# A change to a kernel

A Trainium2 kernel in raw Bass. Each change is traced through the code before it is run; then its result is given, and at the end why.

## The inputs

From the reference program:

~~~python
D_MODEL = 1024
BATCH = 1
SEQ = 256
DEPTH = 1
BRANCH_W = D_MODEL // 2
POOL_WINDOWS = (2, 4, 8, 16)
N_POOL_GROUPS = len(POOL_WINDOWS)
POOL_GROUP_W = BRANCH_W // N_POOL_GROUPS
DILATED_GROUPS = ((128, 1), (512, 4), (2048, 16))
N_ATT_GROUPS = len(DILATED_GROUPS)
HEAD_DIM = 64
HEADS_PER_GROUP = BRANCH_W // HEAD_DIM
N_ATT_HEADS = N_ATT_GROUPS * HEADS_PER_GROUP
QKV_W = N_ATT_HEADS * HEAD_DIM
Q_BLOCK = 128
NUM_BUCKETS = 32
MAX_DISTANCE = 1024
IN_W = 2 * BRANCH_W + 3 * QKV_W + BRANCH_W + 2 * D_MODEL
RMS_EPS = 1e-6
NEG_INF = -1e30
DEPTH_2 = 2
N_MIXERS = 2
N_CONV_LAYERS = (DEPTH_2 + N_MIXERS - 1) // N_MIXERS
N_ATTN_LAYERS = DEPTH_2 // N_MIXERS
CONV_WIDTH = 3
N_HEADS = 16
N_KV_HEADS = 4
HEAD_DIM_2 = D_MODEL // N_HEADS
GROUP = N_HEADS // N_KV_HEADS
WINDOW = 128
BLOCK = 128
NEG_INF_2 = -1e30
N_BUCKETS = 32
MAX_DISTANCE_2 = 128
PEER_HEADS = 8
N_KEYS = 128
N_EXPERTS = N_KEYS * N_KEYS
PEER_TOPK = 16
QUERY_DIM = 256
SUB_DIM = QUERY_DIM // 2
def setup_inputs(seed=0):
    out = dict(first_inputs(seed))
    for name, value in second_inputs(seed + 1).items():
        if name != "x":
            out[name + "_2"] = value
    return out
def setup_inputs(seed=0):
    import zlib
    import numpy as np
    out = dict(_drawn_inputs(seed))
    spreads = {}
    factors = {'b_gate': 8.0,
     'attn_norm_g_2': 8.0,
     'attn_sink_2': 8.0,
     'rel_bias_2': 8.0,
     'ffn_norm_g_2': 8.0,
     'peer_w_q_2': 3.716,
     'peer_subkeys_2': 3.732,
     'peer_u_2': 4.127,
     'peer_v_2': 3.7,
     'final_norm_g_2': 2.873}
    for name, (base, spread) in spreads.items():
        noise = np.random.default_rng([zlib.crc32(name.encode()), seed]).standard_normal(out[name].shape)
        drawn = base * np.exp(spread * noise) if base else spread * noise
        out[name] = __import__('jax').numpy.asarray(drawn.astype(out[name].dtype))
    for name, factor in factors.items():
        out[name] = (out[name] * factor).astype(out[name].dtype)
    return out
~~~

## The kernel

This version passes the check below. Parts that the changes do not touch are left out, as marked.

~~~python
from contextlib import ExitStack
import numpy as np
import concourse.bass as bass
from concourse import mybir
F32 = mybir.dt.float32
U32 = mybir.dt.uint32
ALU = mybir.AluOpType
ACT = mybir.ActivationFunctionType
AX_X = mybir.AxisListType.X
P = 128
SEQ = 256
D = 1024
TILES = SEQ // P
KC = D // P
# ... lines 15 to 17 left out
LOWEST = -3e38
GUESS = float(0x5f3759df)
NEWTON = (-0.7162417485413143, 0.7348672461377994, -0.7937005259840998)
BRANCH = 512
A_IN, A_GATE, Q1, K1, V1, B_GATE, G_LOG = 0, 512, 1024, 2560, 4096, 5632, 6144
GROUPS = ((128, 1), (512, 4), (2048, 16))
NG = len(GROUPS)
HEADS1 = 8
HD = 64
POOL_GROUPS = 4
REL = 512
CLASSES = 4
CLASS = SEQ // CLASSES
ROWS1 = REL + 2 * 2 * CLASS
REACH = SEQ + 2
ATT1 = SEQ + 2 * CLASS
PAIRS1 = HEADS1 // 2
HEADS2 = 16
WINDOW2 = 128
PEER_HEADS = 8
NKEYS = 128
TOPK = 16
EXPERTS = NKEYS * NKEYS
UNITS = PEER_HEADS * TILES
GROUP = 2
RING = 8
RING_GROUPS = RING // GROUP
UNIT_GROUPS = TOPK // GROUP
PF_NORM, PF_CONV, PF_ATT, PF_POOL, PF_BG, PF_CW = 0, 8, 16, 24, 28, 44
PF_ALL = 68
C_ID, C_INV, C_IOTA = 0, 128, 1152
C_ALL = 1168
FILLS = ([3] * 4 + [1] * 9, [3] * 4 + [1] * 11, [3] * 4 + [1] + [2] * 2 + [1] * 6)
QUERY_FILLS = (((0, 10), (1, 11), (2, 10)), ((0, 12), (2, 12), (1, 14)))
FREED_BY = {(0, 10): ("queries", 6), (1, 11): ("queries", 7), (2, 10): ("queries", 8),
            (0, 11): ("q2", 3), (2, 11): ("q2", 4), (1, 12): ("kv2", 4)}
KV_FILL, Q_FILLS, OUT_FILL = (1, 12), ((0, 11), (2, 11)), (1, 13)
# ... lines 55 to 68 stand in the diff
def done_value(b, use):
    return sum(1 for u in range(use + 1) if (b, u) not in FREED_BY)
def step(norm, tile):
    return NORMS.index((norm, tile)) + 1
def buckets(rel, far):
    n = np.abs(rel)
    nf = np.maximum(n, 1).astype(np.float32)
    large = 8 + (np.log(nf / np.float32(8)) / np.float32(np.log(far / 8)) * np.float32(8)).astype(np.int32)
    return np.where(rel > 0, 16, 0) + np.where(n < 8, n, np.minimum(large, 15))
def bucket_table():
    rel = (SEQ - 1) - np.arange(REL)
    inside = np.abs(rel) < SEQ
    rows = []
    for n, (window, dil) in enumerate(GROUPS):
        apart = CLASSES * ((CLASS - 1) - np.arange(2 * CLASS)) if n else rel
        rows.append(np.where((np.abs(apart) < SEQ) & (apart % dil == 0) & (np.abs(apart) <= window // 2), buckets(apart, 1024), 32))
    rows.append(np.where(inside & (np.abs(rel) <= WINDOW2), buckets(-rel, 128), 32))
    return (np.arange(33)[:, None] == np.concatenate(rows)[None, :]).astype(np.float32)
def constants():
    c = np.zeros((P, C_ALL), np.float32)
    c[:, C_ID:C_ID + P] = np.eye(P)
    pos = np.arange(SEQ)
    for g in range(POOL_GROUPS):
        half = 1 << g
        count = np.minimum(pos + half - 1, SEQ - 1) - np.maximum(pos - half, 0) + 1
        c[:, C_INV + g * SEQ:C_INV + (g + 1) * SEQ] = np.float32(1) / count.astype(np.float32)
    c[:, C_IOTA:C_IOTA + TOPK] = np.arange(TOPK)
    return c
def build(nc, A, out):
    with ExitStack() as ctx:
        def sb(name, shape, dt=F32):
            return ctx.enter_context(nc.sbuf_tensor(name, shape, dt))
        def sem(name):
            return ctx.enter_context(nc.semaphore(name))
        bias_rows1 = nc.dram_tensor("bias_rows1", [HEADS1, ROWS1], F32)
        bias_rows2 = nc.dram_tensor("bias_rows2", [HEADS2, REL], F32)
        ps = [ctx.enter_context(nc.psum_tensor(f"ps{i}", [P, 1024], F32)) for i in range(4)]
        psA, psB, psC, psD = ps
        wbuf = sb("wbuf", [P, 3, KC, 512])
        x = sb("x", [P, TILES, D])
        xn = sb("xn", [P, TILES, D])
        hT = sb("hT", [P, KC, SEQ])
# ... lines 111 to 118 left out
        rinv = sb("rinv", [P, TILES])
# ... lines 120 to 124 left out
        def at(first, *shape):
            n = int(np.prod(shape))
            v = arena[:, first:first + n]
# ... lines 128 to 133 left out
        hT4 = at(6144, KC, TILES, 3 * CLASS)
# ... lines 135 to 159 left out
        merged = at(2048, KC, SEQ)
# ... lines 161 to 164 left out
        cT = at(7688, KC, SEQ)
# ... lines 166 to 168 left out
        w4 = at(18464, KC, 512)
        scores = at(24320, TILES, 2 * PEER_HEADS, NKEYS)
# ... lines 171 to 189 left out
        wo2 = (at(4112, KC, 512), at(8208, KC, 512))
        w1 = at(24320, KC, 256)
        qT = at(18464, KC, SEQ)
# ... lines 193 to 251 left out
        kv2_done = sem("kv2_done")
# ... lines 253 to 287 left out
        def cols(w, first, n):
            return w.rearrange("(k p) c -> p k c", p=P)[:, :, first:first + n]
        TURNED_TO = ((psA, psB), (psC, psD), (psD, psB), (psC, psD), (psA, psB))
        def bank1(u):
            return ps[2 + u // 2][:, (u % 2) * 512:(u % 2 + 1) * 512]
        def bank2(n, a):
            return (psB, psC)[n % 2][:, a * 512:(a + 1) * 512]
        def part_views(layer, part):
# ... lines 296 to 300 left out
            else:
                products, keyed = psC[:, buf * 512:(buf + 1) * 512], psD[:, buf * 512:(buf + 1) * 512]
            return (products.rearrange("p (m t) -> p m t", m=4)[:, half], pqT[:, buf, half],
                    keyed.rearrange("p (m n) -> p m n", m=4)[:, half], scores[:, t, 4 * c + half.start:4 * c + half.stop])
        def tile_columns(n, t):
            return TURNED_TO[n][t][:].rearrange("p (c t) -> p c t", c=KC)
        block = ctx.enter_context(nc.Block())
        @block.sync
        def _(sp):
# ... lines 310 to 313 left out
            def load_heads(i, b, first):
                sp.wait_ge(chunk_done[b], ONE + i)
                for g in range(NG):
                    at_col = i * P + first + g * 512
# ... lines 318 to 324 left out
            for i in range(1, PAIRS1):
                for b, first in enumerate((Q1, K1, V1)):
                    load_heads(i, b, first)
            def load(b, use, src):
                if (b, use - 1) in FREED_BY:
                    reader, count = FREED_BY[b, use - 1]
                    sp.wait_ge({"queries": queries_done, "q2": q2_done, "kv2": kv2_done}[reader], count)
# ... lines 332 to 361 left out
            sp.wait_ge(ring_free, RING_GROUPS + UNITS * UNIT_GROUPS)
# ... lines 363 to 380 left out
            for t in range(TILES):
                sp.wait_ge(xn_done, step(6, t))
                sp.dma_start(out[t * P:(t + 1) * P], xn[:, t]).then_inc(out_stored, 16)
            sp.wait_ge(out_stored, 16 * TILES)
        @block.gpsimd
        def _(pool):
# ... lines 387 to 411 left out
            def gathers(layer):
# ... lines 413 to 417 left out
                for unit in range(UNITS * layer, UNITS * (layer + 1)):
                    pool.wait_ge(expert_ready, unit + 1)
                    for g in range(UNIT_GROUPS):
                        pool.wait_ge(ring_free, unit * UNIT_GROUPS + g + 1)
# ... lines 422 to 429 left out
            pool.wait_ge(ring_free, RING_GROUPS + UNITS * UNIT_GROUPS)
# ... lines 431 to 433 left out
        def _(act):
            def norm(k, t):
                nc.scalar.activation(xn[:, t], x[:, t], ACT.Square, accum_out=sumsq[:, t:t + 1]).then_inc(sumsq_done, 1)
# ... lines 437 to 445 left out
            for t in range(TILES):
                act.wait_ge(x_loaded[t], 16)
                norm(0, t)
# ... lines 449 to 452 left out
            nc.scalar.activation(row1[0:HEADS1, :], psC[0:HEADS1, 0:ROWS1], ACT.Copy).then_inc(rows_copied, 1)
# ... lines 454 to 480 left out
            for n, (b, src, dst) in enumerate(((1, psB, sig_a), (2, psC, sig_b))):
                act.wait_ge(chunk_done[b], ONE + 5)
                nc.scalar.activation(dst, src[:], ACT.Sigmoid).then_inc(sig_done, 1)
            for j in range(2):
                act.wait_ge(merged_done, j) if j else act.wait_ge(gates_done, 2)
                for n, (b, src, dst) in ((1, (1, psB, sig_b)), (0, (0, psA, sig_a))):
                    act.wait_ge(chunk_done[b], ONE + 6 + j)
                    for m in range(4):
                        bias = pf[:, PF_BG + 8 * n + 4 * j + m:PF_BG + 8 * n + 4 * j + m + 1]
                        last = nc.scalar.activation(dst[:, m * SEQ:(m + 1) * SEQ], src[:, m * SEQ:(m + 1) * SEQ],
                                                    ACT.Sigmoid, bias=bias)
                    last.then_inc(merge_sig, 1)
            for t in range(TILES):
                act.wait_ge(x_added, t + 1)
                norm(1, t)
                act.wait_ge(xn_done, step(1, t))
                norm(2, t)
# ... lines 498 to 510 left out
                if q > 1:
                    act.wait_ge(keys_done, q - 1)
                nc.scalar.activation(turned, products, ACT.Copy).then_inc(pq_copied, 1)
            def scores_out(layer, part):
                q = NPARTS * layer + part
                _, _, keyed, kept = part_views(layer, part)
                act.wait_ge(keys_done, q + 1)
                nc.scalar.activation(kept, keyed, ACT.Copy).then_inc(scores_ready, 1)
            def keys_out(t):
                to = slice(t * P, (t + 1) * P)
                act.wait_ge(kv2_done, 2 * t + 1)
                nc.scalar.activation(kT2[:, :, to], psA[:, 0:2 * P].rearrange("p (c t) -> p c t", c=2), ACT.Copy).then_inc(k2_copied, 1)
            def values_out(t):
                act.wait_ge(kv2_done, 2 * t + 2)
                nc.scalar.activation(v2[:, t], psA[:, 512:768], ACT.Copy).then_inc(v2_copied, 1)
            def peer(layer):
                base = UNITS * layer
                def mix(unit, g):
                    n = unit * UNIT_GROUPS + g
                    b, e0 = unit % 2, g * GROUP
                    act.wait_ge(dots_done, n + 1)
                    nc.scalar.activation(act_e[:, b, e0:e0 + GROUP], dot[:, b, e0:e0 + GROUP], ACT.Gelu).then_inc(gelu_done, 1)
                    act.wait_ge(gelu_done, n + 1)
                    if g == 0:
                        act.wait_ge(gate_ready, unit + 1)
                    for e in range(e0, e0 + GROUP):
                        last = nc.scalar.activation(coef[:, b, e:e + 1], act_e[:, b, e:e + 1], ACT.Copy, scale=gate[:, b, e:e + 1])
                    last.then_inc(coef_done, 1)
                    act.wait_ge(coef_done, n + 1)
                    act.wait_ge(ring_free, n + 1)
                    for e in range(e0, e0 + GROUP):
                        nc.scalar.activation(diag[:, e % RING], ident, ACT.Copy, scale=coef[:, b, e:e + 1]).then_inc(diag_done, 1)
                for n in range(UNITS * UNIT_GROUPS):
                    v, g = n // UNIT_GROUPS, n % UNIT_GROUPS
                    mix(base + v, g)
                    for out, when in ((queries_out, QUERIES_OUT_AT), (scores_out, SCORES_OUT_AT)):
                        if n in when and (layer or when[n] > 2):
                            out(layer, when[n])
                    if g == 5 and v < UNITS - 1:
                        softmax_exp(base + v + 1)
                    if n == NORM_AT:
                        act.wait_ge(x_added, (4, 8)[layer])
                        norm(3 + 2 * layer, 1)
                    if n == TURNED_ACT_AT:
                        turned_out((2, 4)[layer], 1, None)
                    if v == PEER_HEADS and g == 6:
                        act.wait_ge(x_added, (5, 9)[layer])
                        norm((4, 6)[layer], 0)
                    if layer == 0 and n == TURNED2_AT:
                        turned_out(3, 0, PF_ATT)
                    if layer == 0 and n == KV2_OUT_AT:
                        keys_out(0)
                        values_out(0)
                if layer == 0:
                    nc.scalar.activation(small[:, 60:61], ident[:, 0:1], ACT.Exp)
                act.wait_ge(x_added, (6, 10)[layer])
                norm((4, 6)[layer], 1)
            act.wait_ge(x_added, 3)
            norm(3, 0)
            turned_out(2, 0, None)
            for part in range(2):
                queries_out(0, part)
                scores_out(0, part)
            softmax_exp(0)
            queries_out(0, 2)
            scores_out(0, 2)
            peer(0)
            turned_out(3, 1, PF_ATT)
            keys_out(1)
            def attend(t):
                def copy_probs(n):
                    act.wait_ge(probT2_done, n + 1)
                    if n > 1:
                        act.wait_ge(av2_done, n - 1)
                    nc.scalar.activation(probT2[:, n % 2], psD[:, 0:512], ACT.Copy).then_inc(probT2_copied, 1)
                def exp(n, a):
                    at_col = 2 * (n % 4) + a
                    act.wait_ge(max2_done, 2 * n + a + 1)
                    nc.scalar.activation(prob2[:, n % 3, a], prob2[:, n % 3, a], ACT.Exp, scale=-1.0,
                                         bias=small[:, 16 + at_col:17 + at_col],
                                         accum_out=small[:, 24 + at_col:25 + at_col]).then_inc(exp2_done, 1)
                for p in range(8 + 2):
                    if p >= 2:
                        copy_probs(8 * t + p - 2)
                    if t == 0 and p == 2:
                        values_out(1)
# ... lines 597 to 601 left out
            norm(5, 0)
# ... lines 603 to 610 left out
        def _(pe):
            mm = nc.tensor.matmul
            def turn(n, t, src):
                for c in range(KC):
# ... lines 615 to 619 left out
            def tile_product(dst, b, m, t):
                for k in range(KC):
                    last = mm(dst[:, m * SEQ + t * P:m * SEQ + (t + 1) * P], wbuf[:, b, k, m * P:(m + 1) * P],
                              hT[:, k, t * P:(t + 1) * P], start=(k == 0), stop=(k == KC - 1))
                return last
            def mixer(n, t, j, src, halves=None):
                b, use = MIXER_FILLS[n][j]
                pe.wait_ge(w_landed[b], landed_value(b, use))
                for k in range(KC):
                    if halves is not None and k in (0, KC // 2):
                        pe.wait_ge(halves, 1 if k == 0 else 2)
                    last = mm(ps[t][:, j * 512:(j + 1) * 512], src[:, k, t * P:(t + 1) * P], wbuf[:, b, k],
                              start=(k == 0), stop=(k == KC - 1))
# ... lines 633 to 636 left out
            def columns(dst, b, use, src=hT, k0=0, k1=KC, count=True):
                pe.wait_ge(w_landed[b], landed_value(b, use))
                for m in range(4):
                    for k in range(k0, k1):
                        last = mm(dst[:, m * SEQ:(m + 1) * SEQ], wbuf[:, b, k, m * P:(m + 1) * P], src[:, k - k0],
# ... lines 642 to 645 left out
            for t in range(TILES):
                pe.wait_ge(xn_done, step(0, t))
                turn(0, t, xn)
            for t in range(TILES):
                turned_in(0, t)
            def project(dst, b, i):
                pe.wait_ge(w_landed[b], i * 48 + 48)
                for g in range(NG):
                    for k in range(KC):
                        last = mm(dst[:, g * SEQ:(g + 1) * SEQ], wbuf[:, b, k, g * P:(g + 1) * P], hT[:, k],
                                  start=(k == 0), stop=(k == KC - 1))
                last.then_inc(chunk_done[b], 1)
            def project_values(i):
# ... lines 659 to 661 left out
                for t in range(TILES):
                    for first, cols_of in ((0, slice(0, 2 * P)), (CLASS, slice(2 * P, 3 * P))):
                        for k in range(KC):
                            last = mm(psB[:, t * 512 + cols_of.start:t * 512 + cols_of.stop], hT4[:, k, t, first:first + P],
                                      wbuf[:, 2, k, cols_of], start=(k == 0), stop=(k == KC - 1))
# ... lines 667 to 711 left out
            def bias_rows():
                pe.wait_ge(rb_loaded, 32)
                pe.wait_ge(const_loaded, 32)
                mm(psC[0:HEADS1, 0:REL], rb[0:33, 0:HEADS1], bucket[0:33, 0:REL], start=True, stop=True)
                for n in (1, 2):
                    mm(psC[0:HEADS1, REL + (n - 1) * 2 * CLASS:REL + n * 2 * CLASS], rb[0:33, 8 * n:8 * n + HEADS1],
# ... lines 718 to 745 left out
            columns(psC, 2, 4)
# ... lines 747 to 755 left out
            for j in range(2):
# ... lines 757 to 768 left out
                columns(psC, 2, 5 + j, src=yaT, k0=0, k1=4, count=False)
# ... lines 770 to 774 left out
            def conv_columns(b, dst, t, ms):
                pe.wait_ge(w_landed[b], landed_value(b, 8))
                for m in ms:
                    last = tile_product(dst, b, m, t)
                return last
            pe.wait_ge(xn_done, step(2, 0))
            turn(1, 0, xn)
# ... lines 782 to 786 left out
            turn(1, 1, xn)
# ... lines 788 to 791 left out
            columns(psC, 2, 7)
            columns(psD, 1, 9)
            pe.wait_ge(conv_done, 1)
            columns(psC, 2, 8)
# ... lines 796 to 806 left out
                pe.wait_ge(w4_landed, (16, 48)[layer])
                return w4
            def queries(layer, part, m):
                c, t = PARTS[part]
                q = NPARTS * layer + part
                w = query_weights(layer, part)
                products, _, _, _ = part_views(layer, part)
                first, count = (2 * part, 2) if part < 2 else (0, 4)
                if m == first and q > 1:
                    pe.wait_ge(pq_copied, q - 1)
                for k in range(KC):
                    last = mm(products[:, m - first], w[:, k, m * P:(m + 1) * P], hT[:, k, t * P:(t + 1) * P],
                              start=(k == 0), stop=(k == KC - 1))
                return last, m == first + count - 1
            def keys(layer, part):
                c, t = PARTS[part]
                q = NPARTS * layer + part
                _, turned, keyed, _ = part_views(layer, part)
                first, count = (2 * part, 2) if part < 2 else (0, 4)
                pe.wait_ge(pq_copied, q + 1)
                if q > 1:
                    pe.wait_ge(scores_ready, q if part == 1 else q - 1)
                elif q:
                    pe.wait_ge(scores_ready, q)
                pe.wait_ge(subk_loaded, 16 * (layer + 1))
                for m in range(count):
                    last = mm(keyed[:, m], turned[:, m], subk[:, 4 * c + first + m], start=True, stop=True)
                last.then_inc(keys_done, 1)
            def clear(t):
                pe.wait_ge(zeros_ready, 1)
                for j in range(2):
                    mm(ps[t][:, j * 512:(j + 1) * 512], zeros, xn[:, 0, 0:512], start=True, stop=False, skip_group_check=True)
            def tile_keys(t, c):
                b = KV_FILL[0]
                last = None
                for k in range(KC):
                    last = mm(psA[:, c * P:(c + 1) * P], wbuf[:, b, k, c * P:(c + 1) * P], hT[:, k, t * P:(t + 1) * P],
# ... lines 844 to 854 stand in the diff
                for k in range(KC):
                    last = mm(dst[:, j * P:(j + 1) * P], wbuf[:, b, k, j * P:(j + 1) * P], hT[:, k, t * P:(t + 1) * P], start=(k == 0), stop=(k == KC - 1))
                if j == 3:
                    last.then_inc(q2_done, 1)
            def out_step(t, j, p):
                if t == 0:
                    w = wo2[j]
                else:
                    w = (wbuf[:, OUT_FILL[0]], w4)[j]
                return mm(ps[t][:, j * 512:(j + 1) * 512], hT[:, p, t * P:(t + 1) * P], w[:, p], start=(p == 0), stop=(p == KC - 1),
                          skip_group_check=True)
            def attend(t):
                def scores_of(n):
                    p = n % 8
                    if n > 1:
                        pe.wait_ge(max2_done, 2 * (n - 1))
                    for a in range(2):
                        rows = slice(a * HD, (a + 1) * HD)
                        last = mm(bank2(n, a)[:, 0:SEQ], qT[rows, p, t * P:(t + 1) * P], kT2[rows, p // 4], start=True, stop=True,
                                  skip_group_check=True)
                    last.then_inc(sc2_done, 1)
                def turn_probs(n):
                    pe.wait_ge(norm2_done, n + 1)
                    if n:
                        pe.wait_ge(probT2_copied, n)
                    for m in range(4):
                        last = nc.tensor.transpose(psD[:, m * P:(m + 1) * P],
                                                   prob2[:, n % 3, m // 2, m % 2 * P:(m % 2 + 1) * P], ident)
                    last.then_inc(probT2_done, 1)
                def times_v(n):
                    pe.wait_ge(probT2_copied, n + 1)
                    if n:
                        pe.wait_ge(att2_copied, n)
                    for a in range(2):
                        kv = 2 * (n % 8 // 4) + a
                        for kt in range(2):
                            last = mm(psD[a * HD:(a + 1) * HD, 512:512 + P], v2[:, kt, kv * HD:(kv + 1) * HD],
# ... lines 892 to 894 left out
                for p in range(8 + 4):
                    n = 8 * t + p
                    if p < 8:
                        scores_of(n)
                    if t == 0 and p == 1:
                        tile_values(1)
                    if 0 <= p - 2 < 8:
                        turn_probs(n - 2)
                    if p == 3:
                        pe.wait_ge(v2_copied, 2)
                    if 0 <= p - 3 < 8:
                        times_v(n - 3)
                    if t == 0 and p >= 4:
                        pe.wait_ge(att2_copied, p - 3)
                        if p == 4:
                            pe.wait_ge(wo2_landed, 32)
                        out_step(0, 0, p - 4)
                        last = out_step(0, 1, p - 4)
                        if p == 11:
                            last.then_inc(mixer_out, 1)
            def peer(layer):
                base = UNITS * layer
                def weighted(unit, t, g):
                    n = unit * UNIT_GROUPS + g
                    for e in range(g * GROUP, (g + 1) * GROUP):
                        pe.wait_ge(diag_done, unit * TOPK + e + 1)
                        for s in range(2):
                            last = mm(ps[t][:, s * 512:(s + 1) * 512], diag[:, e % RING],
                                      ring[:, e % RING, D + s * 512:D + (s + 1) * 512],
                                      start=False, stop=False, skip_group_check=True)
                    last.then_inc(ring_free, 1)
                for n in range(UNITS * UNIT_GROUPS):
                    v, g = n // UNIT_GROUPS, n % UNIT_GROUPS
                    weighted(base + v, v // PEER_HEADS, g)
                    if n in QUERY_AT and (layer or QUERY_AT[n][0] > 2):
                        if QUERY_AT[n] == (5, 0):
                            turned_in((2, 4)[layer], 1)
# ... lines 932 to 940 stand in the diff
                            pe.wait_ge(w4_landed, 32)
                        out_step(1, j, first)
                        last = out_step(1, j, first + 1)
                        if first == 6:
                            last.then_inc(out2_done if j else chunk_done[OUT_FILL[0]], 1)
                    if n == TURN_AT:
                        pe.wait_ge(x_added, (4, 8)[layer])
                        pe.wait_ge(xn_done, step(3 + 2 * layer, 1))
                        turn((2, 4)[layer], 1, xn)
                    if n == CLEAR_AT:
                        turned_in((2, 4)[layer], 1)
                        clear(1)
                    if layer == 0:
# ... lines 954 to 970 stand in the diff
                    last.then_inc(queries_done, 1)
            mixer(1, 0, 0, cT, conv_done)
            mixer(1, 0, 1, cT, conv_done)
            mixer(1, 1, 0, cT)
            pe.wait_ge(x_added, 3)
            pe.wait_ge(xn_done, step(3, 0))
            turn(2, 0, xn)
            turned_in(2, 0)
            query_part(0, 0, 0)
            query_part(0, 0, 1)
            keys(0, 0)
            mixer(1, 1, 1, cT)
            query_part(0, 1, 2)
            query_part(0, 1, 3)
            clear(0)
            keys(0, 1)
            for m in range(4):
                query_part(0, 2, m)
            keys(0, 2)
            peer(0)
            for j in (2, 3):
                tile_queries(psC[:, 512:1024], 0, 1, j)
            pe.wait_ge(xn_done, step(4, 1))
            turn(3, 1, xn)
            turned_in(3, 1)
            pe.wait_ge(v2_copied, 1)
            tile_keys(1, 0)
            tile_keys(1, 1)
            pe.wait_ge(edges_zero, 1)
            pe.wait_ge(q2_copied, 2)
            pe.wait_ge(k2_copied, 2)
            attend(0)
            pe.wait_ge(probT2_copied, 8)
            for j in range(3):
                tile_queries(psD[:, 0:512], 1, 0, j)
            pe.wait_ge(x_added, 7)
            pe.wait_ge(xn_done, step(5, 0))
            turn(4, 0, xn)
            tile_queries(psD[:, 0:512], 1, 0, 3)
            turned_in(4, 0)
            query_part(1, 0, 0)
            query_part(1, 0, 1)
            keys(1, 0)
            for j in range(4):
                tile_queries(psD[:, 512:1024], 1, 1, j)
            query_part(1, 1, 2)
            query_part(1, 1, 3)
            keys(1, 1)
            pe.wait_ge(q2_copied, 4)
            attend(1)
            pe.wait_ge(att2_copied, 16)
            pe.wait_ge(scores_ready, NPARTS + 2)
            clear(0)
            peer(1)
        @block.vector
        def _(dve):
            class Chain:
                first, n = 0, 0
                def link(self, ins):
                    self.n += 1
                    ins.then_inc(dve_step, 1)
                    dve.wait_ge(dve_step, self.first + self.n)
                def loop(self, i, per):
                    self.before, self.first, self.n, self.per = self.first + self.n, i * per + (self.first + self.n), 0, per
                def end(self, times):
                    assert self.n == self.per, self.n
                    self.first, self.n = self.before + times * self.per, 0
            chain = Chain()
            link = chain.link
            def norm(k, t, gains, dst):
                dve.wait_ge(sumsq_done, step(k, t))
                m, y, z = meansq[:, t:t + 1], root[:, t:t + 1], rinv[:, t:t + 1]
                link(nc.vector.tensor_scalar(m, sumsq[:, t:t + 1], 1.0 / D, EPS, ALU.mult, ALU.add))
                link(nc.vector.tensor_scalar(y.bitcast(U32), m.bitcast(U32), 1, None, ALU.logical_shift_right))
                link(nc.vector.tensor_scalar(y.bitcast(U32), y.bitcast(U32), -1.0, GUESS, ALU.mult, ALU.add))
                link(nc.vector.tensor_scalar(y, y, NEWTON[0], None, ALU.mult))
                for n, scaled in enumerate(NEWTON):
                    to = z if n == len(NEWTON) - 1 else y
                    link(nc.vector.scalar_tensor_tensor(out=z, in0=y, scalar=m, in1=y, op0=ALU.mult, op1=ALU.mult))
                    link(nc.vector.scalar_tensor_tensor(out=to, in0=z, scalar=-3.0 * scaled * scaled, in1=y, op0=ALU.add, op1=ALU.mult))
                if gains is None:
                    nc.vector.tensor_scalar(dst[:, t], x[:, t], z, None, ALU.mult).then_inc(xn_done, 1)
                else:
                    dve.wait_ge(gain_loaded, 16 * gains)
                    nc.vector.scalar_tensor_tensor(out=dst[:, t], in0=x[:, t], scalar=z, in1=gain_row[:],
                                                   op0=ALU.mult, op1=ALU.mult).then_inc(xn_done, 1)
            def turned_out(n, t, gain):
                dve.wait_ge(tile_turned, 2 * n + t + 1)
                src, to = tile_columns(n, t), slice(t * P, (t + 1) * P)
                if gain is None:
                    last = nc.vector.tensor_copy(hT[:, 4:8, to], src[:, 4:8])
                else:
                    for c in range(4, 8):
                        last = nc.vector.tensor_scalar(hT[:, c, to], src[:, c], pf[:, gain + c:gain + c + 1], None, ALU.mult)
                last.then_inc(tile_turned_dve, 1)
            def residual(n, t):
                if t == 0:
                    dve.wait_ge(mixer_out, n + 1)
                elif n < 2:
                    for b, use in MIXER_FILLS[n]:
                        dve.wait_ge(chunk_done[b], ONE + use + 1)
                else:
                    dve.wait_ge(chunk_done[OUT_FILL[0]], ONE + done_value(*OUT_FILL))
                    dve.wait_ge(out2_done, 1)
                nc.vector.tensor_tensor(x[:, t], ps[t][:], x[:, t], ALU.add).then_inc(x_added, 1)
            for t in range(TILES):
                norm(0, t, None, xn)
            dve.wait_ge(param_loaded, 16)
            for t in range(TILES):
                turned_out(0, t, PF_NORM)
            dve.wait_ge(tile_turned_act, 2)
            dve.wait_ge(tile_turned_dve, 2)
            classes = by_class(hT)
            for t in range(TILES):
                nc.vector.tensor_copy(hT4[:, :, t, 0:P].rearrange("p k (r a) -> p k r a", r=2), classes[:, :, 2 * t:2 * t + 2])
                last = nc.vector.tensor_copy(hT4[:, :, t, P:3 * CLASS], classes[:, :, 2 * t])
            last.then_inc(hT4_done, 1)
            dve.wait_ge(hank0_loaded, 32)
            for t in range(TILES):
                back = by_class(hank0[:, :, 2 * t:2 * t + SEQ][:, :, ::-1])
                nc.vector.tensor_copy(bias1[:, t, :, 0:SEQ].rearrange("p h (r a) -> p h r a", r=CLASSES), back)
            dve.wait_ge(hank4_loaded, 64)
            for t in range(TILES):
                last = nc.vector.tensor_copy(bias1[:, t, :, SEQ:ATT1].rearrange("p h (j a) -> p h j a", j=2), hank4[:, :, :, ::-1])
            link(last)
            def row_max(i, u):
# ... lines 1097 to 1132 left out
            def window(dst, src, g, lo, hi, shift):
                left = 1 if shift == 0 else shift
                link(nc.vector.tensor_tensor(dst[:, g:4, PAD + lo:PAD + hi], src[:, g:4, PAD + lo - left:PAD + hi - left],
# ... lines 1136 to 1148 left out
            nc.vector.tensor_tensor(gate_b, psC[:], sig_b, ALU.mult).then_inc(gates_done, 1)
# ... lines 1150 to 1160 left out
            for j in range(2):
                dve.wait_ge(merge_sig, 2 * j + 2)
                dve.wait_ge(chunk_done[2], ONE + 6 + j)
                nc.vector.tensor_tensor(prod_a, psC[:], sig_a, ALU.mult)
# ... lines 1165 to 1168 left out
            for t in range(TILES):
                residual(0, t)
                norm(1, t, 1, x)
                dve.wait_ge(xn_done, step(1, t))
                norm(2, t, None, xn)
                turned_out(1, t, PF_CONV)
            dve.wait_ge(pads_zero, 2)
            for j in range(2):
                dve.wait_ge(gc_copied, j + 1)
                dve.wait_ge(chunk_done[2], ONE + 8 + j)
                link(nc.vector.tensor_tensor(cu[:, :, 1:1 + SEQ], psC[:].rearrange("p (m t) -> p m t", m=4),
                                             gate_c.rearrange("p (m t) -> p m t", m=4), ALU.mult))
                for tap in range(3):
                    for m in range(4):
                        w = pf[:, PF_CW + tap * KC + 4 * j + m:PF_CW + tap * KC + 4 * j + m + 1]
# ... lines 1184 to 1193 left out
            def peer(layer, attend=None):
# ... lines 1195 to 1215 left out
                def topk_keys(v):
                    top16(lambda p, r: top_v[:, p, 8 * r:8 * r + 8], lambda p, r: top_i[:, p, 8 * r:8 * r + 8],
                          lambda p: scores[:, v // PEER_HEADS, 2 * (v % PEER_HEADS) + p], 2)
# ... lines 1219 to 1232 left out
                def topk_experts(v):
# ... lines 1234 to 1240 left out
                    if unit > 1:
                        dve.wait_ge(ring_free, RING_GROUPS + (unit - 1) * UNIT_GROUPS)
# ... lines 1243 to 1248 left out
                def dots(v, g):
                    unit = base + v
                    for e in range(g * GROUP, (g + 1) * GROUP):
                        dve.wait_ge(landed[e % RING], 16 * (unit * (TOPK // RING) + e // RING + 1))
                        last = nc.vector.tensor_tensor_reduce(out=ring[:, e % RING, 0:D], in0=xn[:, v // PEER_HEADS],
# ... lines 1254 to 1257 left out
                def tile_out(t):
                    dve.wait_ge(ring_free, RING_GROUPS + UNIT_GROUPS * (base + PEER_HEADS * (t + 1)))
                    nc.vector.tensor_tensor(x[:, t], ps[t][:], x[:, t], ALU.add).then_inc(x_added, 1)
                base = UNITS * layer
                def scores_of(v):
                    head, t = v % PEER_HEADS, v // PEER_HEADS
                    part = head if v < 2 else PARTS.index((head // 2, t))
                    dve.wait_ge(scores_ready, NPARTS * layer + part + 1)
                    apart()
                residual(1 + layer, 0)
                norm(3 + 2 * layer, 0, 2 + layer, xn)
                turned_out((2, 4)[layer], 0, None)
                if layer:
                    queries2_out(1, 0, psD)
                scores_of(0)
                topk_keys(0)
                topk_grid()
                topk_pairs()
                topk_onehots()
                topk_experts(0)
                if layer:
                    queries2_out(1, 1, psD)
                    attend(1)
                gates(0)
                for n in range(UNITS * UNIT_GROUPS):
                    v, g = n // UNIT_GROUPS, n % UNIT_GROUPS
                    later = v < UNITS - 1
                    dots(v, g)
                    if later and g == 0:
                        scores_of(v + 1)
                        topk_keys(v + 1)
                    if later and g == 1:
                        topk_grid()
                    if later and g == 2:
                        topk_pairs()
                    if later and g == 3:
                        topk_onehots()
                    if later and g == 4:
                        topk_experts(v + 1)
                    if v == PEER_HEADS and g == 5:
                        tile_out(0)
                    if v == PEER_HEADS and g == 6:
                        norm((4, 6)[layer], 0, (None, 4)[layer], xn)
                    if later and g == 6:
                        gates(v + 1)
                    if n == RESIDUAL_AT:
                        residual(1 + layer, 1)
                    if n == NORM_AT:
                        norm(3 + 2 * layer, 1, 2 + layer, xn)
                    if n == TURNED_DVE_AT:
                        turned_out((2, 4)[layer], 1, None)
                    if layer == 0:
                        if n == TURNED2_AT:
                            turned_out(3, 0, PF_ATT)
                        if n == Q2_OUT_AT:
                            queries2_out(0, 0, psC)
                tile_out(1)
                norm((4, 6)[layer], 1, (None, 4)[layer], xn)
            def queries2_out(t, c, src):
                dve.wait_ge(q2_done, 2 * t + c + 1)
                rows = src[:, c * 512:(c + 1) * 512].rearrange("p (j t) -> p j t", j=4)
                nc.vector.tensor_scalar(qT[:, 4 * c:4 * c + 4, t * P:(t + 1) * P], rows[:, :, ::-1], HD ** -0.5, None, ALU.mult)\
                    .then_inc(q2_copied, 1)
            def attend(t):
                def row_max(n, a):
                    p, at_col = n % 8, 2 * (n % 4) + a
                    if a == 0:
                        dve.wait_ge(sc2_done, n + 1)
                        if n > 2:
                            dve.wait_ge(probT2_done, n - 2)
                    nc.vector.tensor_tensor_reduce(out=prob2[:, n % 3, a], in0=bank2(n, a)[:, 0:BIAS2],
                                                   in1=bias2[t][:, 8 * (p // 4) + 4 * a + p % 4], scale=-1.0, scalar=-LOWEST,
                                                   op0=ALU.add, op1=ALU.min, accum_out=small[:, 16 + at_col:17 + at_col])\
                        .then_inc(max2_done, 1)
                def normalise(n):
                    first = 2 * (n % 4)
                    dve.wait_ge(exp2_done, 2 * n + 2)
                    link(nc.vector.reciprocal(small[:, 32 + first:34 + first], small[:, 24 + first:26 + first]))
                    for a in range(2):
                        last = nc.vector.tensor_scalar(prob2[:, n % 3, a, 0:SEQ], prob2[:, n % 3, a, 0:SEQ],
                                                       small[:, 32 + first + a:33 + first + a], None, ALU.mult)
                    last.then_inc(norm2_done, 1)
                def heads_out(n):
                    dve.wait_ge(av2_done, n + 1)
                    nc.vector.tensor_copy(hT[:, n % 8, t * P:(t + 1) * P], psD[:, 512:512 + P][:, ::-1]).then_inc(att2_copied, 1)
                dve.wait_ge(bias2_loaded[t], 16)
                for p in range(8 + 4):
                    n = 8 * t + p
# ... lines 1346 to 1353 left out
            queries2_out(0, 1, psC)
# ... lines 1355 to 1359 left out
            for held in (psB, psC):
# ... lines 1361 to 1392 left out
~~~

## The check

Each version is built for the chip and then run in the instruction-level simulator with its race detector on. The run must end, and the outputs must be finite and agree with the reference within bounds. A version can fail by a data race, a semaphore race, a deadlock, NaN or inf, wrong values, a read of memory that it has not written, or a refusal by the build. The simulator fills memory that was never written with NaN and refuses most reads of bytes that still belong to an earlier tile.

## Change 1, to the kernel above

~~~diff
--- before.py
+++ after.py
@@ -55,14 +55,15 @@
 MIXER_FILLS = (((0, 7), (1, 7)), ((1, 10), (2, 9)))
 PARTS = ((0, 0), (0, 0), (1, 0), (2, 0), (3, 0), (0, 1), (1, 1), (2, 1), (3, 1))
 NPARTS = len(PARTS)
-PART_SLOTS = {2: (1, 2, 3, 4), 3: (16, 17, 18, 19), 4: (23, 25, 27, 29), 5: (32, 34, 36, 38), 6: (41, 43, 45, 47),
-              7: (50, 52, 54, 56), 8: (60, 62, 64, 66)}
+PART_SLOTS = {2: (1, 2, 4, 5), 3: (7, 8, 10, 11), 4: (27, 29, 31, 33), 5: (42, 44, 46, 48), 6: (52, 54, 56, 58),
+              7: (64, 67, 70, 73), 8: (78, 81, 86, 89)}
+OUT_SLOTS = (13, 14, 16, 17, 19, 20, 22, 23)
 QUERY_AT = {n: (part, m) for part, at_groups in PART_SLOTS.items() for m, n in enumerate(at_groups)}
 QUERIES_OUT_AT = {at_groups[-1] + 1: part for part, at_groups in PART_SLOTS.items()}
 KEYS_AT = {at_groups[-1] + 2: part for part, at_groups in PART_SLOTS.items()}
 SCORES_OUT_AT = {at_groups[-1] + 3: part for part, at_groups in PART_SLOTS.items()}
-OUT_AT, RESIDUAL_AT, NORM_AT, TURN_AT, TURNED_ACT_AT, TURNED_DVE_AT, CLEAR_AT = 5, 14, 15, 20, 21, 22, 30
-TURN2_AT, TURNED2_AT, KV2_AT, KV2_OUT_AT, Q2_AT, Q2_OUT_AT = 80, 82, 84, 88, (88, 96), 97
+RESIDUAL_AT, NORM_AT, TURN_AT, TURNED_ACT_AT, TURNED_DVE_AT, CLEAR_AT = 25, 26, 32, 33, 34, 38
+TURN2_AT, TURNED2_AT, KV2_AT, KV2_OUT_AT, Q2_AT, Q2_OUT_AT = 82, 84, (91, 92, 94, 95), 97, ((98, 100, 102, 104), (107, 110)), 105
 NORMS = [(0, 0), (0, 1), (1, 0), (2, 0), (1, 1), (2, 1), (3, 0), (3, 1), (4, 0), (4, 1), (5, 0), (5, 1), (6, 0), (6, 1)]
 def landed_value(b, use):
     return 16 * sum(FILLS[b][:use + 1])
@@ -844,11 +845,12 @@
                               start=(k == 0), stop=(k == KC - 1))
                 if c == 1:
                     last.then_inc(kv2_done, 1)
-            def tile_values(t):
+            def tile_values(t, first=0, end=KC):
                 b = KV_FILL[0]
-                for k in range(KC):
+                for k in range(first, end):
                     last = mm(psA[:, 512:768], hT[:, k, t * P:(t + 1) * P], wbuf[:, b, k, 256:512], start=(k == 0), stop=(k == KC - 1))
-                last.then_inc(kv2_done, 1)
+                if end == KC:
+                    last.then_inc(kv2_done, 1)
             def tile_queries(dst, t, c, j):
                 b, use = Q_FILLS[c]
                 pe.wait_ge(w_landed[b], landed_value(b, use))
@@ -932,9 +934,9 @@
                         query_part(layer, *QUERY_AT[n])
                     if n in KEYS_AT and (layer or KEYS_AT[n] > 2):
                         keys(layer, KEYS_AT[n])
-                    if layer and OUT_AT <= n < OUT_AT + 8:
-                        j, first = (n - OUT_AT) // 4, (n - OUT_AT) % 4 * 2
-                        if n == OUT_AT:
+                    if layer and n in OUT_SLOTS:
+                        j, first = OUT_SLOTS.index(n) // 4, OUT_SLOTS.index(n) % 4 * 2
+                        if n == OUT_SLOTS[0]:
                             pe.wait_ge(att2_copied, 16)
                             pe.wait_ge(w_landed[OUT_FILL[0]], landed_value(*OUT_FILL))
                         if j:
@@ -954,17 +956,18 @@
                         if n == TURN2_AT:
                             pe.wait_ge(xn_done, step(4, 0))
                             turn(3, 0, xn)
-                        if n == KV2_AT:
+                        if n == KV2_AT[0]:
                             pe.wait_ge(w_landed[KV_FILL[0]], landed_value(*KV_FILL))
                             turned_in(3, 0)
                             tile_keys(0, 0)
-                        if n == KV2_AT + 1:
+                        if n == KV2_AT[1]:
                             tile_keys(0, 1)
-                        if n == KV2_AT + 2:
-                            tile_values(0)
+                        if n in KV2_AT[2:]:
+                            h = KV2_AT[2:].index(n)
+                            tile_values(0, h * KC // 2, (h + 1) * KC // 2)
                         for c in range(2):
-                            if Q2_AT[c] <= n < Q2_AT[c] + (8, 4)[c] and (n - Q2_AT[c]) % 2 == 0:
-                                tile_queries(psC[:, c * 512:(c + 1) * 512], 0, c, (n - Q2_AT[c]) // 2)
+                            if n in Q2_AT[c]:
+                                tile_queries(psC[:, c * 512:(c + 1) * 512], 0, c, Q2_AT[c].index(n))
             def query_part(layer, part, m):
                 last, ends = queries(layer, part, m)
                 if ends:
~~~

### Trace

1. Hunks in order.
- Constants: `PART_SLOTS` moves query parts 2 to 8. The derived `QUERIES_OUT_AT`, `KEYS_AT` and `SCORES_OUT_AT` follow at last slot +1, +2 and +3. This touches psC, psD, pq_copied, keys_done, scores_ready and the weight fills.
- `OUT_SLOTS` replaces `OUT_AT`, so the output projection of tile 1 goes from n = 5..12 to 13..23. It touches psB, wbuf slot 1, w4, chunk_done[1] and out2_done.
- Residual, norm, turn and clear move from 14, 15, 20, 21, 22, 30 to 25, 26, 32, 33, 34, 38. This touches psB and xn tile 1.
- The TURN2/KV2/Q2 slots move to 82, 84, 91..95, 97, 98..104, 107, 110 and 105. This touches psC, psA and qT.
- `tile_values` gains a k range and increments kv2_done only when `end == KC`.
- The output-step condition indexes `OUT_SLOTS`.
- The KV2 and Q2 conditions index tuples.

2. Derived tables. UNITS = 16 and UNIT_GROUPS = 8, so n runs 0..127. Queries-out slots are 6, 12, 34, 49, 59, 74, 90. Keys slots are 7, 13, 35, 50, 60, 75, 91. Scores-out slots are 8, 14, 36, 51, 61, 76, 92. No two parts share a slot.

3. Do the scores arrive in time for `scores_of(v + 1)`? It is called at n = 8v. Unit 2 needs part 2 at n = 8, and ACT makes it at n = 8. On DVE, `dots(v, g)` precedes `scores_of`, so ACT's `mix(8)` gets dots_done 9. gate_ready 2 came from `gates(1)` at n = 6. PE did keys at n = 7. There is no cycle through this point alone. Units 4, 6, 8, 10, 12 and 14 ask at 24, 40, 56, 72, 88 and 104. Their scores come at 14, 36, 51, 61, 76 and 92, all earlier.

4. Residual of tile 1. In layer 1, DVE at n = 25 waits out2_done and chunk_done[1], which PE increments at n = 23 and 17. `dots(25)` is already issued by then. ACT's norm at 26 waits x_added 4 or 8, which residual gives at 25. PE turns at 32, copies follow at 33 and 34, and `turned_in` plus `clear(1)` come at 38, before part 5 at 42 and before tile 1's weighted sums at 64. This order holds.

5. Split `tile_values`. h = 0 gives k 0..3 and h = 1 gives k 4..7 with `end == KC`, so there is one increment. Start is at k = 0 and stop at k = 7. `tile_keys(0, 1)` at n = 92 finishes before the group begins and writes psA[:,128:256], another bank than 512:768. Between the halves only `weighted` runs, on ps[1] = psB. The group stays whole. ACT copies at 97, after 95. The default arguments keep `tile_values(1)` intact.

6. Q2 slots. c = 0 takes j 0..3 at 98, 100, 102, 104, and q2_done rises at j = 3. DVE reads at 105. c = 1 takes j 0, 1 at 107, 110, and `for j in (2, 3)` after `peer(0)` supplies the rest. qT (18464..) overlaps w4 (18464..22560). w4's last layer 0 reader should be part 8 at n = 89, and DVE writes qT only after q2_done from n = 104. That overlap closes on `dve.wait_ge(q2_done, 2 * t + c + 1)`.

7. Part 8 against the second turn. Part 8 now runs at 78, 81, 86, 89, while `turn(3, 0, xn)` comes at n = 82. `TURNED_TO[3][0]` is psC, and eight 128-column chunks fill all 1024 columns. Part 8's products lie in a 512-column half of psC under the printed `else` branch; the branch condition is left out. In the old version part 8 ended at 66 and was copied at 67, before the turn at 80. Now the products of m = 0 and 1 are overwritten at 82, and ACT's `queries_out` at 90 copies turned activations in their place. That gives wrong finite layer 0 scores for c = 3, tile 1.

8. Is step 7 also a race? At n = 86 PE writes psC again, and `turned_in(3, 0)` comes only at 91. The copies sit at 84 on ACT and DVE. PE's `weighted` at 86 waits diag_done, which ACT issues after its own turned copy at 84 and which rests on dots that DVE issued after its copy. ScalarE and VectorE queues are strict FIFO in the Trainium skill's account (PSUM page), so the reads seem ordered ahead of the write. The remaining effect is values, not a certain race.

9. Weight slots of the moved parts in layer 0. `QUERY_FILLS[0]` is (0,10), (1,11), (2,10). `FREED_BY` frees them at queries_done 6, 7, 8, which are parts 5, 6, 7 with c = 0, 1, 2. So the tuple is indexed by c. Part 3 at n = 7 in layer 0 reads (2,10), and its predecessor (2,9) was used by `mixer(1, 1, 1, cT)` before `peer(0)`. That is fine.

10. Weight slots in layer 1. `QUERY_FILLS[1]` is (0,12), (2,12), (1,14). Part 3 is `PARTS[3] = (2, 0)`, so c = 2 and its weights are fill 14 of wbuf slot 1. `OUT_FILL = (1, 13)` is the fill before it in the same slot. Formerly the output steps with j = 0 read it at 5..8 and part 3 began at 16. Now part 3 begins at n = 7, while j = 0 output steps are at 13, 14, 16, 17.

11. Follow it. At layer 1, n = 7, PE calls `query_part(1, 3, 0)`, and `query_weights` must wait w_landed[1] for `landed_value(1, 14)` = 16*(12 + 11) = 368. The load of (1,14) may start only when fill 13 has been read. (1,13) is not in `FREED_BY`, so its release is the chunk_done[1] increment, `last.then_inc(out2_done if j else chunk_done[OUT_FILL[0]], 1)`, with first = 6 and j = 0, now at n = 17. SP waits for PE's n = 17, and PE waits at n = 7 for SP. The else body of `load` is left out, but `done_value` counts exactly the fills outside `FREED_BY`, and `residual` waits for that same count. Without such a wait, fill 14 could overwrite unread output weights.

12. Does anything else release it? PE is in order and `attend(1)` has no output steps for t = 1, since `out_step(0, ...)` is under `t == 0`. So nothing else increments chunk_done[1]. Once PE stops, ring_free stalls, the gathers stop, and ACT and DVE run dry. The w4 path is different: part 4 starts at 27, after out2_done at 23, so it would be served.

13. Weighing. The layer 0 overwrite of psC damages values, but these are compared only after the run ends. The run cannot end, because layer 1 stops at n = 7 on every schedule, with PE needing fill (1,14) before it has consumed (1,13). A deadlock is forecast. Wrong values rank second, and a race on psC is a lesser possibility.

Verdict before the run: it deadlocks (chance of passing: 2 in 100).

### Result

The version deadlocked.

~~~text
DeadlockException: Deadlock detected!
simulate(): machine quiescent with 9 timeline(s) still parked — deadlock:
  Core 0: SP waits for PE, PE waits for SP.
  Core 0: SP is stuck at I-181 (DMACopy, kernel.py:335): chunk_done1 (Sem128) is 12 and must be >= 13. PE I-8329 (Matmult, kernel.py:866) would add 1, but comes 91 instructions after I-8210, where PE is stuck.
  Core 0: PE is stuck at I-8210 (EventSemaphore, just before kernel.py:819): w_landed1 (Sem125) is 352 and must be >= 368. SP I-181 (DMACopy, kernel.py:335) would add 16, but SP is stuck at it.
  Core 0: DVE is stuck at I-11602 (EventSemaphore, just before kernel.py:1205): scores_ready (Sem178) is 11 and must be >= 12. ACT I-3947 (Activation, kernel.py:519) would add 1, but ACT is stuck at it; 6 more instructions would add to it.
  Core 0: ACT is stuck at I-3947 (Activation, kernel.py:519): keys_done (Sem177) is 11 and must be >= 12. PE I-8225 (Matmult, kernel.py:834) would add 1, but comes 13 instructions after I-8210, where PE is stuck; 6 more instructions would add to it.
  Core 0: PL is stuck at I-1362 (EventSemaphore, just before kernel.py:427): ring_free (Sem195) is 140 and must be >= 141. PE I-8231 (Matmult, kernel.py:924) would add 1, but comes 17 instructions after I-8210, where PE is stuck; 119 more instructions would add to it.
~~~

## Trying a fix

Step 11: SP's chunk_done1, 12 of 13, awaits the j = 0 output step at n = 17, while PE's w_landed1, 352 of 368, awaits fill (1,14) at n = 7. Output must precede part 3. Step 7's psC overwrite is mended too: part 8 must end before the turn.

~~~diff
--- before.py
+++ after.py
@@ -56,7 +56,7 @@
 PARTS = ((0, 0), (0, 0), (1, 0), (2, 0), (3, 0), (0, 1), (1, 1), (2, 1), (3, 1))
 NPARTS = len(PARTS)
-PART_SLOTS = {2: (1, 2, 4, 5), 3: (7, 8, 10, 11), 4: (27, 29, 31, 33), 5: (42, 44, 46, 48), 6: (52, 54, 56, 58),
-              7: (64, 67, 70, 73), 8: (78, 81, 86, 89)}
-OUT_SLOTS = (13, 14, 16, 17, 19, 20, 22, 23)
+PART_SLOTS = {2: (1, 2, 4, 5), 3: (17, 18, 19, 20), 4: (27, 29, 31, 33), 5: (42, 44, 46, 48), 6: (52, 54, 56, 58),
+              7: (64, 67, 70, 73), 8: (75, 76, 78, 79)}
+OUT_SLOTS = (7, 8, 10, 11, 12, 13, 14, 15)
 QUERY_AT = {n: (part, m) for part, at_groups in PART_SLOTS.items() for m, n in enumerate(at_groups)}
 QUERIES_OUT_AT = {at_groups[-1] + 1: part for part, at_groups in PART_SLOTS.items()}
~~~

Fill (1,13) is released at n = 11, before part 3 asks for (1,14) at 17, and part 3's scores come at 23, ahead of 24. Part 8 is copied at 80 and its keys wait for that copy at 81, before the turn at 82. The remaining risk is a left-out line that assumes older slots, or a psA or psC hazard in the moved KV2 and Q2 slots; the printed waits appear to cover them. Chance of passing: 85 in 100.

The patched version passed the check.

The run confirms that the wait cycle is gone; the patched version was not run on a chip. The patch cures the fault. "Output must precede part 3" is too wide: only the j = 0 steps must. It gives up much of the spread of the output steps and of parts 3 and 8. By the printed slots, moving `TURN2_AT` and its followers past part 8's keys would also take away the psC overlap, but that was not run. The new slots of part 8 were not tested alone either.

## Why change 1 failed

The rule is in `landed_value`, `done_value` and the release in the output step: fills of one weight slot are read in load order, by an in-order PE. Before the change the j = 0 output steps stood ahead of part 3. For psC the rule is that products are copied out before a turn reuses their columns; part 8 formerly ended well before the turn. A chip would hang as well: the debugging page of the Trainium skill lists unsatisfiable semaphore waits as a cause.

The trace in hindsight. The forecast was right. Steps 10 and 11 decided it. Step 11 rested on the left-out body of `load`; the message settles that doubt, since SP stands in a DMA that waits on chunk_done1. Step 7 rested on a left-out branch and named a second fault in layer 0. The run stopped in layer 1, and outputs are compared only after the end, so the effect on values was not shown. The patched version does not have that overlap, and its pass does not test step 7 alone. Step 8's pair ran in layer 0, and no race was reported on it.

To carry over. When slots of in-order PE work that share a weight buffer are moved, list every reader per buffer by fill number for each layer, and check that the last reader of each fill is issued before the first wait for the next fill.
